# A change to a kernel

A Trainium2 kernel in Tile. Each change is traced through the code before it is run; then its result is given, and at the end why.

## The inputs

From the reference program:

~~~python
D_MODEL = 1024
BATCH = 1
SEQ = 1024
DEPTH = 1
DEC_BATCH = 8
DEC_SEQ = 1
PAST_LEN = 8192
PAGE_SIZE = 128
D_MIX = D_MODEL
GROUP_W = D_MIX // 4
S5_CH = 16
S5_GROUPS = GROUP_W // S5_CH
S5_P = 64
SSD_HEADDIM = 64
SSD_HEADS = GROUP_W // SSD_HEADDIM
SSD_NGROUPS = 2
SSD_N = 64
SSD_CONV = 4
SSD_XBC = GROUP_W + 2 * SSD_NGROUPS * SSD_N
SSD_CHUNK = 64
HG_EXPAND = 64
HG_HEADS = GROUP_W // HG_EXPAND
HG_DV = GROUP_W // HG_HEADS
LB_FLOOR = 1e-30
GLA_HEADS = 4
GLA_DK = GROUP_W // 2 // GLA_HEADS
GLA_DV = GROUP_W // GLA_HEADS
GLA_RANK = 16
GLA_TAU = 16.0
VEC_CHUNK = 32
D_FF = 4 * D_MODEL
EPS = 1e-6
SPLITS = (GROUP_W,
          GROUP_W, SSD_XBC, SSD_HEADS,
          HG_HEADS * HG_EXPAND, HG_HEADS * HG_EXPAND, HG_HEADS * HG_DV, GROUP_W,
          GLA_HEADS * GLA_DK, GLA_HEADS * GLA_DK, GLA_HEADS * GLA_DV, GROUP_W, GLA_RANK)
N_IN = sum(SPLITS)
SPLIT_POINTS = tuple(int(v) for v in np.cumsum(SPLITS)[:-1])
_first_inputs = setup_inputs
~~~

The reference program's inputs, by name, type and shape:

~~~text
x_prompt: float32 [1, 1024, 1024]
x_sample: float32 [8, 1, 1024]
state_s5_re: float32 [1, 8, 16, 64]
state_s5_im: float32 [1, 8, 16, 64]
state_ssd_conv: float32 [1, 8, 3, 512]
state_ssd: float32 [1, 8, 4, 64, 64]
state_hgrn: float32 [1, 8, 4, 64, 64]
state_gla: float32 [1, 8, 4, 32, 64]
norm_mix_g: float32 [1, 1024]
w_in: float32 [1, 1024, 2836]
s5_lam_re: float32 [1, 16, 64]
s5_lam_im: float32 [1, 16, 64]
s5_log_dt: float32 [1, 16]
s5_b_re: float32 [1, 16, 64, 16]
s5_b_im: float32 [1, 16, 64, 16]
s5_c_re: float32 [1, 16, 16, 64]
s5_c_im: float32 [1, 16, 16, 64]
s5_d: float32 [1, 256]
s5_w_glu: float32 [1, 256, 256]
s5_b_glu: float32 [1, 256]
ssd_conv_w: float32 [1, 4, 512]
ssd_conv_b: float32 [1, 512]
ssd_dt_bias: float32 [1, 4]
ssd_a_log: float32 [1, 4]
ssd_d: float32 [1, 4]
ssd_norm_g: float32 [1, 256]
hg_lb_logits: float32 [1, 256]
hg_norm_g: float32 [1, 256]
gla_w_gk2: float32 [1, 16, 128]
gla_b_gk: float32 [1, 128]
gla_norm_g: float32 [1, 64]
w_out: float32 [1, 1024, 1024]
norm_mlp_g: float32 [1, 1024]
w_up: float32 [1, 1024, 4096]
w_down: float32 [1, 4096, 1024]
norm_final_g: float32 [1024]
~~~

## The kernel

This version passes the check below. Parts that the changes do not touch are left out, as marked.

~~~python
import math
from contextlib import ExitStack
import numpy as np
import concourse.bass as bass
import concourse.tile as tile
from concourse import mybir
F32 = mybir.dt.float32
F32R = mybir.dt.float32r
I32 = mybir.dt.int32
AF = mybir.ActivationFunctionType
OP = mybir.AluOpType
T = 1032
TP = 1024
NS = 8
HW = [512, 520]
H0 = [0, 512]
CK = [[(0, 512)], [(0, 260), (260, 520)]]
WM = 520
EPS = 1e-6
MAGIC = 12582912.0
IN_TILES = {
    'u0': 'u', 'u1': 'u',
    'z0': [(256, 384)], 'z1': [(384, 512)],
    'x0': [(512, 640)], 'x1': [(640, 768)], 'x2': [(768, 896)], 'x3': [(896, 1024)],
    'hq0': [(1028, 1156)], 'hq1': [(1156, 1284)],
    'hf0': [(1284, 1412)], 'hf1': [(1412, 1540)],
    'hi0': [(1540, 1668)], 'hi1': [(1668, 1796)],
    'hg0': [(1796, 1924)], 'hg1': [(1924, 2052)],
    'gq0': [(2052, 2180)], 'gk0': [(2180, 2308)],
    'gv0': [(2308, 2436)], 'gv1': [(2436, 2564)],
    'gg0': [(2564, 2692)], 'gg1': [(2692, 2820)],
    'dl': [(2820, 2836), 16, (1024, 1028), 92],
}
IN_ORDER = ['u0', 'u1', 'hi0', 'hi1', 'hf0', 'hf1', 'hq0', 'hq1', 'dl', 'gk0', 'gq0', 'gv0', 'gv1',
            'x0', 'x1', 'x2', 'x3', 'hg0', 'hg1', 'gg0', 'gg1', 'z0', 'z1']
S5_PERM = np.arange(256).reshape(8, 2, 16).transpose(1, 2, 0).reshape(256)
def _layout(items):
    d, o = {}, 0
    for n, w in items:
        d[n] = (o, w)
        o += w
    return d, o
PRM, NPRM = _layout([('g1', 8), ('g2', 8), ('gf', 8), ('cw', 16), ('cb', 4), ('dtb', 4), ('alog', 4),
# ... lines 44 to 46 left out
CST, NCST = _layout([('ident', 128), ('tri', 128), ('mneg', 128), ('o1024', 128), ('bo64', 128), ('o256', 128),
                     ('ones', 128), ('id32', 32), ('sel2', 2), ('sel4', 4)])
def host_consts():
    c = np.zeros((128, NCST), np.float32)
    def put(n, v):
        o, w = CST[n]
        c[:, o:o + w] = v
# ... lines 54 to 71 left out
class Prio:
    def __init__(self, tc, off):
        self.tc, self.off = tc, off
    def __enter__(self):
        self.tc.cur_priority += self.off
    def __exit__(self, *a):
        self.tc.cur_priority -= self.off
def width(ap):
    return int(np.prod(ap.shape[1:]))
class Kern:
    def __init__(self, tc, ctx, I, O):
        self.tc, self.nc, self.ctx, self.I, self.O = tc, tc.nc, ctx, I, O
        self.uid = 0
        self.pe = self.lat = self.dlat = 0.0
    def first(self):
        return Prio(self.tc, -1000000)
    def n(self, s):
        self.uid += 1
        return f"{s}_{self.uid}"
    def b(self, shape, name='t'):
        pool, tag, nb = self.here[:3]
        return pool.tile([128] + list(shape), F32, tag='b' + tag, name=self.n(name), bufs=nb)
    def q8(self, shape, name='t'):
        pool, tag = self.here[:2]
        return pool.tile([128] + list(shape), F32, tag='q' + tag, name=self.n(name), bufs=2)
    def sm(self, shape, tag, dt=F32, bufs=1):
        return self.smp.tile([128] + list(shape), dt, tag=tag, name=self.n(tag), bufs=bufs)
    def px(self, name='px'):
        tags = self.here[3]
        tags.append(tags.pop(0))
        return self.ps.tile([128, 512], F32, tag=tags[0], name=self.n(name), bufs=2)
    def pm(self, name='pm'):
        return self.ps.tile([128, 512], F32, tag='pm', name=self.n(name), bufs=4)
    def prm(self, n):
        o, w = PRM[n]
        return self.PR[:, o:o + w]
    def p5(self, n):
        o, w = PS5[n]
        return self.P5[:, o:o + w]
    def cst(self, n):
        o, w = CST[n]
        return self.CS[:, o:o + w]
    def act(self, out, in_, f=AF.Copy, **k):
        self.lat += 250 + width(out) / 1.2
        return self.nc.scalar.activation(out, in_, f, **k)
    def dve(self, out):
        self.lat += 90 + width(out) / 0.96
    def tt(self, out, a, b_, op=OP.mult):
        self.dve(out)
        return self.nc.vector.tensor_tensor(out, a, b_, op)
    def ts(self, out, a, s1, s2=None, op0=OP.mult, op1=None):
        self.dve(out)
        if s2 is None:
            return self.nc.vector.tensor_scalar(out, a, s1, None, op0=op0)
        return self.nc.vector.tensor_scalar(out, a, s1, s2, op0=op0, op1=op1)
    def stt(self, out, a, s, b_, op0, op1):
        self.dve(out)
        return self.nc.vector.scalar_tensor_tensor(out, a, s, b_, op0=op0, op1=op1)
    def cp(self, out, a):
        self.dve(out)
        return self.nc.vector.tensor_copy(out, a)
    def after(self, inst, other):
        self.tc.add_manual_dep(inst.ins, other.ins.name, mybir.DependencyInfo(mybir.DependencyClass.NoSync, mybir.DependencyReason.DATA),
                               reason='order')
    def mm(self, out, l, r, start=True, stop=True, token=None):
        n, m = width(r), width(l)
        if l.dtype == F32R:
            self.pe += n / 2.4
        elif m > 64:
            self.pe += 426 if n < 128 else 1.7 * n
        else:
            self.pe += max(80, 1.05 * n) if m > 32 else max(34, 0.58 * n)
        i = self.nc.tensor.matmul(out, l, r, start=start, stop=stop)
        if token:
            self.tc.stamp_issue_order_token(i.ins, token)
        return i
    def dma(self, out, in_):
        self.dlat = 3200
        return self.nc.sync.dma_start(out, in_)
    def tr(self, out, in_, k=128, base=0):
        self.pe += 109
        o = CST['ident'][0]
        return self.nc.tensor.transpose(out, in_, self.CS[base:base + k, o + base:o + base + k])
    def split(self, hi, lo, x):
        self.act(hi, x)
        self.tt(lo, x, hi.bitcast(F32), OP.subtract)
    def mixed(self, hf, k, x):
        w = HW[hf]
        if 'dbg' in self.O:
            self.dma(self.O['dbg'][k, :, H0[hf]:H0[hf] + w], x[:, :w])
        if self.M[hf] is None:
            self.dma(self.MX[hf][k], x[:, :w])
            self.stored[hf].append(k)
        else:
            self.mix_split(hf, k, x)
    def mix_split(self, hf, k, x):
        M, w = self.M[hf], HW[hf]
        self.split(M[:, k, :w], M[:, 8 + k, :w], x[:, :w])
    def mix_load(self, hf, ks):
        w = HW[hf]
        for k in ks:
            x = self.mp.tile([128, WM], F32, tag='b', name=self.n('mx'), bufs=13)
            self.dma(x[:, :w], self.MX[hf][k])
            self.mix_split(hf, k, x)
    def wprep(self, src, off=-1000000, parts=1, pool=None, pin=False):
        with Prio(self.tc, off):
            pool, nb = (pool, 4) if pool else (self.wp, 2)
            raw = pool.tile([128, 1024], F32, tag='raw', name=self.n('raw'), bufs=2)
            hi = pool.tile([128, 1024], F32R, tag='hi', name=self.n('hi'), bufs=nb)
            lo = pool.tile([128, 1024], F32R, tag='lo', name=self.n('lo'), bufs=nb)
            for c in range(0, 1024, 1024 // parts):
                c = slice(c, c + 1024 // parts)
                d = self.nc.sync.dma_start(raw[:, c], src[:, c])
                if pin:
                    self.tc.keep_in_program_order(d)
                self.split(hi[:, c], lo[:, c], raw[:, c])
        return hi, lo
    def mm3(self, hf, ps, whi, wlo, xhi, xlo, start, stop):
        for a, (w, x) in enumerate(((whi, xhi), (whi, xlo), (wlo, xhi))):
            for p, (c0, c1) in zip(ps, CK[hf]):
                self.mm(p[:, :c1 - c0], w, x[:, c0:c1], start=start and a == 0, stop=stop and a == 2)
    def rstd(self, out, ssq, newton=True):
        self.act(out, ssq, AF.Ln, bias=self.epsb)
        self.act(out, out, AF.Exp, scale=-0.5)
        if newton:
            n = out.shape[-1]
            t = self.sp.tile([128, 512], F32, tag='nw', name=self.n('nw'), bufs=1)[:, :n]
            self.tt(t, out, out)
            self.stt(t, ssq, EPS, t, OP.add, OP.mult)
            self.ts(t, t, -0.5, 1.5, OP.mult, OP.add)
            self.last = self.tt(out, out, t)
# ... lines 203 to 217 left out
    def drive(self, main, *strands):
        active = [[g, 0.0, None, [], here] for g, here in strands]
        main_ok, main_on, main_here = None, True, (None, None, None, ['px', 'py'])
        while main_on or active:
            can = main_on and (main_ok is None or main_ok())
            ready = [a for a in active if (a[2] is None or a[2]()) and not a[3]]
            a = min(ready, key=lambda a: a[1]) if ready else None
            if a and (a[1] <= self.pe or not can):
                self.pe = max(self.pe, a[1])
                self.lat = self.dlat = 0.0
                a[2], self.here = None, a[4]
                try:
                    r = next(a[0])
                except StopIteration:
                    active.remove(a)
                    for q in active:
                        if a in q[3]:
                            q[3].remove(a)
                            q[1] = max(q[1], self.pe + self.wait())
                    continue
                a[1] = self.pe + self.wait()
                if isinstance(r, list):
                    a[3] = [[g, a[1], None, [], a[4]] for g in r]
                    active += a[3]
                else:
                    a[2] = r
            else:
                assert can, "neither can go on"
                self.here = main_here
                try:
                    main_ok = next(main)
                except StopIteration:
                    main_on = False
    def wait(self):
        return self.lat * 1.5 + self.dlat + 400
    def need(self, hf, *names):
        return lambda: self.done[hf].issuperset(names)
    def setup(self):
        tc, nc, ctx = self.tc, self.nc, self.ctx
        pool = lambda n, **k: ctx.enter_context(tc.tile_pool(name=n, bufs=1, **k))
        self.cpool = pool("cp")
        self.wp = pool("wp")
        self.sp = pool("sp")
        self.hp = pool("hp")
        self.dp = pool("dp", space=bass.MemoryType.DRAM)
        self.ps = pool("ps", space=bass.MemoryType.PSUM)
        self.PR = self.cpool.tile([128, NPRM], F32, name='PR')
        self.CS = self.cpool.tile([128, NCST], F32, name='CS')
        self.MK = self.cpool.tile([128, 80], I32, name='MK')
        with Prio(tc, -4000000):
            nc.sync.dma_start(self.PR, self.I['prm'])
        self.epsb = self.cpool.tile([128, 1], F32, name='epsb')
        nc.vector.memset(self.epsb, EPS)
        self.PJ = [{n: self.dp.tile([64, 1024] if n in ('u0', 'u1') else [128, w], F32, name=f'pj{n}{h}') for n in IN_ORDER}
                   for h, w in enumerate(HW)]
        self.XD = [[self.dp.tile([128, w], F32, name=f'xd{h}{n}') for n in range(8)] for h, w in enumerate(HW)]
        self.MX = [[self.dp.tile([128, w], F32, name=f'mx{h}{n}') for n in range(8)] for h, w in enumerate(HW)]
        self.PJS = [self.dp.tile([128, NS], F32, name=f'pjs{s}') for s in range(2)]
        self.rpool = None
        self.steps = [None, None]
        self.stored = [[], []]
        self.X, self.M, self.done = [None, None], [None, None], [set(), set()]
    def slab(self, name):
        return self.hp.tile([128, 16, WM], F32R, tag='H', name=self.n(name), bufs=1)
    def right(self, name):
        if self.rpool is not None:
            self.rpool.close()
        self.rpool = ExitStack()
        return self.rpool.enter_context(self.tc.tile_pool(name=name, bufs=1, reuse_waits='tile', side='right'))
    def slab_right(self, name):
        return self.right(name).tile([128, 16, WM], F32R, name=name)
    def rows(self, name):
        return self.hp.tile([128, WM], F32, tag='R', name=self.n(name), bufs=2)
    def prep_x(self, hf):
        nc, w = self.nc, HW[hf]
        Hs = self.slab('xB') if hf else self.slab_right('xA')
        self.X[hf] = Hs
        for k in range(8):
            if hf:
                x, sq = (self.sp.tile([128, WM], F32, tag='io', name=self.n(n), bufs=4)[:, :w] for n in ('x', 'sq'))
            else:
                x, sq = (self.b([WM], n)[:, :w] for n in ('x', 'sq'))
            d = nc.sync.dma_start(x, self.I['xT'][k, :, H0[hf]:H0[hf] + w])
            if hf:
                self.tc.keep_in_program_order(d)
            else:
                if k in (0, 2, 4):
                    self.W0.append(self.wprep(self.I['w_in'][k // 2], 0, 1 if k else 2))
            g = self.prm('g1')[:, k:k + 1]
            self.act(Hs[:, k, :w], x, AF.Copy, scale=g)
            with Prio(self.tc, 0 if hf else 500000):
                self.act(sq, x, AF.Square)
            self.stt(Hs[:, 8 + k, :w], x, g, Hs[:, k, :w].bitcast(F32), OP.mult, OP.subtract)
            yield sq
    def sum_rows(self, hf, ps, x, start, stop):
        for p, (c0, c1) in zip(ps, CK[hf]):
            self.mm(p[:, :c1 - c0], self.cst('o1024'), x[:, c0:c1], start, stop)
    def row_factors(self, hf, ps):
        R = self.rows('R')
        for p, (c0, c1) in zip(ps, CK[hf]):
            self.rstd(R[:, c0:c1], p[:, :c1 - c0])
        return R
    def square_factors(self, hf, ssq):
        ps = [self.px() for _ in CK[hf]]
        self.sum_rows(hf, ps, ssq, True, True)
        with self.first():
            return self.row_factors(hf, ps)
    def product(self, hf, wt, Hs):
        hi, lo = wt
        ps = [self.pm() for _ in CK[hf]]
        w = HW[hf]
        for k in range(8):
            s = slice(k * 128, (k + 1) * 128)
            self.mm3(hf, ps, hi[:, s], lo[:, s], Hs[:, k, :w], Hs[:, 8 + k, :w], k == 0, k == 7)
            yield
        return [(p[:, :c1 - c0], c0, c1) for p, (c0, c1) in zip(ps, CK[hf])]
    def inproj(self, hf):
        Hs, pend = self.X[hf], []
        ssq = self.sp.tile([128, WM], F32, tag='ssq', name=self.n('ssq'), bufs=1) if hf == 0 else None
        pr = [self.ps.tile([128, 512], F32, tag='py', name='pr', bufs=2)] if hf == 0 else None
        for i, name in enumerate(IN_ORDER):
            if hf == 0 and 4 <= i < 12:
                with self.first():
                    sq = next(self.px1)
                    if i == 4:
                        self.cp(ssq, sq)
                    else:
                        self.tt(ssq, ssq, sq, OP.add)
            if hf == 0 and i == 16:
                ps = [self.pm() for _ in CK[1]]
                self.sum_rows(1, ps, ssq, True, True)
                with self.first():
                    self.R1 = self.row_factors(1, ps)
            wt = self.W0.pop(0) if self.W0 else self.wprep(self.I['w_in'][i])
            ps = yield from self.product(hf, wt, Hs)
            if i == 1 and hf == 0:
                for k in range(8):
                    self.sum_rows(hf, pr, self.sq0[k], k == 0, k == 7)
                with self.first():
                    self.R0 = self.row_factors(hf, pr)
                self.R0_ins = self.last
                self.done[0].add('R0')
            pend.append((name, ps))
            if hf or i >= 2:
                for a in pend:
                    with self.first():
                        self.spill(hf, self.R1 if hf else self.R0, *a)
                pend = []
    def spill(self, hf, R, name, ps):
        nc, w = self.nc, HW[hf]
        e = self.sp.tile([128, WM], F32, tag='io', name=self.n('ev'), bufs=4)
        if name in ('u0', 'u1'):
            for p, c0, c1 in ps:
                n1 = min(c1, 512)
                a, nn = c0 // 4, (n1 - c0) // 4
# ... lines 373 to 388 left out
        self.done[hf].add(name)
    def get(self, hf, name):
        t = self.b([WM], name)
        self.dma(t[:, :HW[hf]], self.PJ[hf][name])
        return t
    def s5_setup(self):
        nc, P = self.nc, self.p5
        s5 = self.s5p
        self.P5 = s5.tile([128, NPS5], F32, name='P5')
# ... lines 398 to 409 left out
        c1 = 6.28125
# ... lines 411 to 425 left out
        self.L = L = s5.tile([128, 2, 8, 5], F32, name='Lpow')
# ... lines 427 to 462 left out
        def cmul(ore, oim, a_re, a_im, b_re, b_im, t1, t2, neg_im=False):
            self.tt(t1, a_re, b_re)
            self.tt(t2, a_im, b_im)
            self.tt(ore, t1, t2, OP.subtract)
            self.tt(t1, a_re, b_im)
            self.tt(t2, a_im, b_re)
            if neg_im:
                self.stt(oim, t1, -1.0, t2, OP.mult, OP.subtract)
            else:
                self.tt(oim, t1, t2, OP.add)
# ... lines 473 to 476 left out
        W = self.q8([2, 8, 128], 'W')
        self.Q = s5.tile([128, 2, 8, 128], F32, name='Q')
# ... lines 479 to 512 left out
        self.sn, self.cs = s5.tile([128, 8, 128], F32, name='sn'), s5.tile([128, 8, 128], F32, name='cs')
# ... lines 514 to 518 left out
        self.m4 = s5.tile([128, 8], F32, name='m4')
        self.ts(a4, ar, 4.0)
        self.aexp(self.m4, a4, w)
        self.G = s5.tile([128, 2, 8, 128], F32, name='G')
# ... lines 523 to 539 left out
        Kd = self.dp.tile([2, 16, 8, 7, 16], F32, name='Kd')
        z = self.sm([2, 48], 's5z')
        nc.vector.memset(z, 0.0)
        self.nc.gpsimd.dma_start(bass.AP(tensor=Kd.tensor, offset=Kd.offset, ap=[[224, 128], [112, 2], [1, 48]]), z)
# ... lines 544 to 548 left out
        self.TT = s5.tile([128, 8, 128], F32, name='TT')
# ... lines 550 to 556 left out
        self.hc = s5.tile([128, 2, 8], F32, name='hc')
        self.hl = s5.tile([128, 2, 8], F32, name='hl')
        nc.vector.memset(self.hl, 0.0)
        nc.vector.memset(self.hc, 0.0)
    def s5(self, hf):
        nc = self.nc
        ns = 8 * hf
        N = 128 + ns
        yd = self.dp.tile([128, 8, N], F32, name=f'yd{hf}')
        yield self.need(hf, 'u0', 'u1')
        U = self.q8([8, 128 + 2 * ns], 'U')
# ... lines 568 to 576 left out
        Y = self.q8([8, N], 'Y')
# ... lines 578 to 691 left out
    def vtok(self, v):
        V = self.b([4, 128], 'V')
        p = self.px()
        for c in range(4):
            self.tr(p[:, c * 128:(c + 1) * 128], v[:, c * 128:(c + 1) * 128])
        self.act(V, p.rearrange("p (a b) -> p a b", a=4))
        return V
    def srows(self, vs):
        p = self.px()
        for i in range(2):
            self.tr(p[:8, i * 128:(i + 1) * 128], vs[i][:, 512:520])
        s = self.sm([256], 'srow')
        self.act(s[:8], p[:8, :256])
        return s
    def gated(self, hf, nm, q, k, f, vn, Tp, H, sel, state, o_state, p_state, mixi, gn, gates):
        nc = self.nc
        KD = 128 // H
        w = HW[hf]
        vs = [self.get(hf, n) for n in vn]
        S = self.smp.tile([128, Tp, 5, 64], F32, tag=nm + 'S', name=self.n('S'))
# ... lines 712 to 716 left out
        Q = self.q8([Tp, H, 512], 'Q')
        nc.gpsimd.memset(Q, 0.0)
        yield
        V = [self.vtok(v) for v in vs]
        if hf:
            sv = self.dp.tile([8, 256], F32, name=nm + 'sv')
            self.dma(sv, self.srows(vs)[:8])
        pr = []
# ... lines 725 to 737 left out
        D = self.b([16, 32], 'D')
        self.tt(D, self.cst('id32')[:, None, :].to_broadcast([128, 16, 32]), dg[:, :16, None].to_broadcast([128, 16, 32]))
        P = self.q8([16, 128], 'P')
        nc.gpsimd.memset(P, 0.0)
        F = [None] * Tp
        yield [self.levels(t, Tp, H, KD, Q, k[t], f[t], D, P, F) for t in range(Tp)]
        for b_ in range(4):
# ... lines 745 to 767 left out
        for ot in range(2):
# ... lines 769 to 781 left out
        if hf:
            po = self.px('pos')
            sts, qbs = [], []
            for t in range(Tp):
                st, vb = self.b([8, 64], 'st'), self.b([8, 64], 'vb')
                self.dma(st, state[:, t])
                for s in range(H):
                    self.dma(vb[s * KD:(s + 1) * KD], bass.AP(tensor=sv.tensor, offset=sv.offset + (t * H + s) * 64,
                                                              ap=[[0, KD], [256, 8], [1, 64]]))
                qb = self.smp.tile([128, H, 8], F32, tag=nm + 'qb', name=self.n('qb'), bufs=Tp)
                nc.vector.memset(qb, 0.0)
                bc = lambda x: x[t][:, 512:520, None].to_broadcast([128, 8, 64])
                self.tt(st, st, bc(f))
                self.tt(vb, vb, bc(k))
                self.tt(st, st, vb, OP.add)
                self.dma(o_state[:, t], st)
                for s in range(H):
                    r = slice(s * KD, s * KD + KD)
                    self.cp(qb[r, s], q[t][r, 512:520])
                sts.append(st)
                qbs.append(qb)
            yield
            for t in range(Tp):
                for s in range(H):
                    h = t * H + s
                    for b_ in range(8):
                        self.mm(po[64 * (h % 2):64 * (h % 2) + 64, (h // 2) * 8 + b_:(h // 2) * 8 + b_ + 1], sts[t][:, b_],
                                qbs[t][:, s, b_:b_ + 1])
            for ot in range(2):
                self.act(o[ot][:, 512:520], po[:, ot * 8:ot * 8 + 8])
        sq, rs = (self.q8([2, WM], n) for n in ('osq', 'ors'))
        for ot in range(2):
            self.act(sq[:, ot, :w], o[ot][:, :w], AF.Square)
        yield self.need(hf, *gates)
        for ot in range(2):
            for c0, c1 in CK[hf]:
                p = self.px()
                self.mm(p[:, :c1 - c0], self.cst('bo64'), sq[:, ot, c0:c1])
                self.act(rs[:, ot, c0:c1], p[:, :c1 - c0], AF.Ln, bias=self.epsb)
        self.act(rs[:, :, :w], rs[:, :, :w], AF.Exp, scale=-0.5)
        for ot in range(2):
            gt = self.get(hf, gates[ot])
            self.stt(gt[:, :w], o[ot][:, :w], gn[ot], gt[:, :w], OP.mult, OP.mult)
            self.tt(gt[:, :w], gt[:, :w], rs[:, ot, :w])
            self.mixed(hf, mixi + ot, gt)
    def levels(self, t, Tp, H, KD, Q, kt, ft, D, P, F):
        nc = self.nc
# ... lines 829 to 831 left out
        for l in range(7):
# ... lines 833 to 869 left out
            nf = self.smp.tile([128, n2], F32, tag=f'F{l}', name=self.n('F'), bufs=2)
# ... lines 871 to 885 left out
    def hgrn_setup(self):
        lb, t = self.sm([2], 'lb'), self.sm([2], 'lbt')
        lg = self.prm('lbl')
        self.tt(t, lg, lg, OP.subtract)
        self.act(t, t, AF.Exp)
        self.nc.vector.reciprocal(lb, t)
        self.tt(t, t, lb)
        self.tt(lb, t, t, OP.subtract)
        self.lbf, self.ol = self.sm([2], 'lbf'), self.sm([2], 'lbo')
        self.ts(self.lbf, lb, 1e-30, None, OP.max)
        self.ts(self.ol, lb, -1.0, 1.0, OP.mult, OP.add)
    def hgrn(self, hf):
# ... lines 898 to 900 left out
        for i in range(2):
            z = self.get(hf, f'hf{i}')
            sp, sn = self.b([WM], 'sp'), self.b([WM], 'sn')
            self.act(sp[:, :w], z[:, :w], AF.Sigmoid)
# ... lines 905 to 908 left out
            k.append(sn)
        q = [self.get(hf, f'hq{i}') for i in range(2)]
        yield from self.gated(hf, 'hg', q, k, f, ['hi0', 'hi1'], 2, 2, self.cst('sel2'), self.I['st_hg'], self.O['s_hg'], self.O['p_hg'],
                   4, [self.prm('hng')[:, i:i + 1] for i in range(2)], ['hg0', 'hg1'])
    def gla(self, hf):
        w = HW[hf]
        yield self.need(hf, 'dl', 'gq0', 'gk0', 'gv0', 'gv1')
        dl = self.get(hf, 'dl')
        yield
        al, t1 = self.b([WM], 'al'), self.b([WM], 'gt')
        bg = self.prm('bgk')
        for c0, c1 in CK[hf]:
            p = self.px()
            self.mm(p[:, :c1 - c0], self.prm('wgk')[:16], dl[:16, c0:c1])
            self.act(t1[:, c0:c1], p[:, :c1 - c0], AF.Abs, bias=bg)
            self.ts(al[:, c0:c1], p[:, :c1 - c0], bg, 0.0, OP.add, OP.min)
        self.act(t1[:, :w], t1[:, :w], AF.Exp, scale=-1.0)
        self.act(t1[:, :w], t1[:, :w], AF.Ln, bias=1.0)
        self.tt(al[:, :w], al[:, :w], t1[:, :w], OP.subtract)
        self.act(al[:, :w], al[:, :w], AF.Exp, scale=1.0 / 16)
        q = self.get(hf, 'gq0')
        self.ts(q[:, :w], q[:, :w], 32.0 ** -0.5)
        k = self.get(hf, 'gk0')
        yield from self.gated(hf, 'gl', [q], [k], [al], ['gv0', 'gv1'], 1, 4, self.cst('sel4'), self.I['st_gl'], self.O['s_gl'],
                   self.O['p_gl'], 6, [self.prm('gng')] * 2, ['gg0', 'gg1'])
    def ssd_setup(self):
        self.halo = self.smp.tile([128, 4, 3], F32, tag='halo', name='halo')
        self.nc.vector.memset(self.halo, 0.0)
        self.da = self.smp.tile([128, 4], F32, tag='da', name='da')
        self.aexp(self.da, self.prm('alog'), 4)
    def ssd_steps(self, hf):
        nc = self.nc
        yield self.need(hf, 'dl')
        dl = self.get(hf, 'dl')
        yield
        p = self.px()
        for c in range(4):
            self.tr(p[:, c * 4:c * 4 + 4], dl[32:36, c * 128:(c + 1) * 128], 4, 32)
        W = 20
        g = lambda n: self.sm([W], 'dt' + n)
        x = g('x')
        nc.vector.memset(x, 0.0)
        dtb = self.prm('dtb')
        self.tt(x[:, :16].rearrange("p (c h) -> p c h", h=4), p[:, :16].rearrange("p (c h) -> p c h", h=4),
                dtb[:, None, :].to_broadcast([128, 4, 4]), OP.add)
        if hf:
            self.tr(p[:8, 32:36], dl[32:36, 512:520], 4, 32)
            self.tt(x[:8, 16:], p[:8, 32:36], dtb[:8], OP.add)
        nx, e, d, s, s2, y, dt_ = (g(c) for c in 'nedsqyt')
        self.ts(nx, x, -1.0)
        self.tt(nx, nx, x, OP.min)
        self.aexp(e, nx, W)
        self.ts(d, e, 2.0, None, OP.add)
        nc.vector.reciprocal(d, d)
        self.tt(s, e, d)
        self.tt(s2, s, s)
        self.ts(y, s2, 2.0 / 15, 2.0 / 13, OP.mult, OP.add)
        for j in (11, 9, 7, 5, 3, 1):
            self.tt(y, y, s2)
            self.ts(y, y, 2.0 / j, None, OP.add)
        self.tt(y, y, s)
        self.stt(dt_, x, 0.0, y, OP.max, OP.add)
        la = g('l')
        v = lambda t: t.rearrange("p (c h) -> p c h", h=4)
        self.stt(v(la), v(dt_), -1.0, self.da[:, None, :].to_broadcast([128, 5, 4]), OP.mult, OP.mult)
        yield
        p = self.px()
        self.mm(p[:, 0:16], self.cst('tri'), la[:, :16])
        self.mm(p[:, 64:80], self.cst('ones'), la[:, :16])
        cum, tot, wt = g('c'), g('o'), g('w')
        self.cp(cum[:, :16], p[:, 0:16])
        self.cp(tot[:, :16], p[:, 64:80])
        self.tt(wt[:, :16], tot[:, :16], cum[:, :16], OP.subtract)
        self.act(wt[:, :16], wt[:, :16], AF.Exp)
        dec = self.sm([4, 2], 'dec')
        tv = tot[:, :16].rearrange("p (c g s) -> p c g s", g=2, s=2)
        for g_ in range(2):
            r = slice(64 * g_, 64 * g_ + 64)
            self.act(dec[r], tv[r, :, g_], AF.Exp)
        yield
        p = self.px()
        self.tr(p[:16, :128], cum[:, :16])
        cr = self.sm([128], 'cr')
        self.cp(cr[:16], p[:16, :128])
        cd = self.dp.tile([16, 128], F32, name=f'cd{hf}')
        self.dma(cd, cr[:16])
        self.steps[hf] = dt_, la, cum, wt, dec, cd
        self.done[hf].add('steps')
    def ssd(self, hf):
# ... lines 998 to 1025 left out
        X, B, C = xa[:2], xa[2], xa[3]
        dt_, la, cum, wt, dec, cd = self.steps[hf]
        E = self.q8([16, 128], 'E')
        self.dma(E, bass.AP(tensor=cd.tensor, offset=cd.offset, ap=[[0, 128], [1, 2048]]))
# ... lines 1030 to 1041 left out
        S = self.smp.tile([128, 5, 2, 64], F32, tag='ssS', name=self.n('S'))
# ... lines 1043 to 1063 left out
        for g_ in range(2):
# ... lines 1065 to 1072 left out
        for g_ in range(2):
# ... lines 1074 to 1082 left out
        for g_ in range(2):
# ... lines 1084 to 1094 left out
        if hf:
            ds = self.sm([4], 'ds')
            self.act(ds[:8], la[:8, 16:], AF.Exp)
            sr = self.srows(X)
            srv = sr[:8].rearrange("p (h v) -> p h v", v=64)
            self.tt(srv, srv, dt_[:8, 16:, None].to_broadcast([8, 4, 64]))
            sd = self.dp.tile([8, 256], F32, name='ssdv')
            dd = self.dp.tile([8, 4], F32, name='ssdd')
            self.dma(sd, sr[:8])
            self.dma(dd, ds[:8])
            db = self.sm([8, 2], 'sdb')
            for g_ in range(2):
                self.dma(db[64 * g_:64 * g_ + 64], bass.AP(tensor=dd.tensor, offset=dd.offset + g_ * 2, ap=[[0, 64], [4, 8], [1, 2]]))
            pos = [self.px('pos') for _ in range(2)]
            for s_ in range(2):
                st, vb = self.b([8, 64], 'sst'), self.b([8, 64], 'svb')
                self.dma(st, self.I['st_ssd'][:, s_])
                for g_ in range(2):
                    self.dma(vb[64 * g_:64 * g_ + 64], bass.AP(tensor=sd.tensor, offset=sd.offset + (2 * g_ + s_) * 64,
                                                               ap=[[0, 64], [256, 8], [1, 64]]))
                self.tt(st, st, db[:, :, s_:s_ + 1].to_broadcast([128, 8, 64]))
                self.tt(vb, vb, B[:, 512:520, None].to_broadcast([128, 8, 64]))
                self.tt(st, st, vb, OP.add)
                self.dma(self.O['s_ssd'][:, s_], st)
                yield
                for g_ in range(2):
                    r = slice(64 * g_, 64 * g_ + 64)
                    for b_ in range(8):
                        self.mm(pos[g_][64 * s_:64 * s_ + 64, b_:b_ + 1], st[r, b_], C[r, 512 + b_:513 + b_])
            for g_ in range(2):
                self.act(y[g_][:, 512:520], pos[g_][:, :8])
        sq = []
        yield self.need(hf, 'z0', 'z1')
        for g_ in range(2):
            z = self.get(hf, f'z{g_}')
            self.stt(y[g_][:, :w], X[g_][:, :w], self.prm('dsk')[:, g_:g_ + 1], y[g_][:, :w], OP.mult, OP.add)
            self.tt(y[g_][:, :w], y[g_][:, :w], z[:, :w])
            q = self.b([WM], 'ysq')
            self.act(q[:, :w], y[g_][:, :w], AF.Square)
            sq.append(q)
        yield
        rs = self.b([WM], 'yrs')
        for c0, c1 in CK[hf]:
            p = self.px()
            for g_ in range(2):
                self.mm(p[:, :c1 - c0], self.cst('o256'), sq[g_][:, c0:c1], g_ == 0, g_ == 1)
            self.rstd(rs[:, c0:c1], p[:, :c1 - c0], newton=False)
        for g_ in range(2):
            self.stt(y[g_][:, :w], y[g_][:, :w], self.prm('sng')[:, g_:g_ + 1], rs[:, :w], OP.mult, OP.mult)
            self.mixed(hf, 2 + g_, y[g_])
    def sumsq(self, hf, x, n, ssq):
        w = HW[hf]
        if n == 0:
            self.act(ssq[:, :w], x, AF.Square)
        else:
            sq = self.sp.tile([128, WM], F32, tag='io', name=self.n('sq'), bufs=4)
            self.act(sq[:, :w], x, AF.Square)
            self.tt(ssq[:, :w], ssq[:, :w], sq[:, :w], OP.add)
    def outproj(self, hf):
        nc, w = self.nc, HW[hf]
        H2 = self.slab('h2')
        ssq = self.sp.tile([128, WM], F32, tag='ssq', name=self.n('ssq'), bufs=1)
        for n in range(8):
            wt = self.wprep(self.I['w_out'][n])
            x = self.sp.tile([128, WM], F32, tag='io', name=self.n('x2'), bufs=4)[:, :w]
# ... lines 1160 to 1170 left out
    def mlp(self, hf, H2, ssq):
        nc, w = self.nc, HW[hf]
        X2 = self.fp.tile([128, 8, WM], F32, tag='X2', name=self.n('X2'), bufs=1)
        for n in range(8):
            nc.sync.dma_start(X2[:, n, :w], self.XD[hf][n])
        R = None
        for fb in range(8):
            A = []
            for f in range(4):
                wt = self.wprep(self.I['w_up'][fb * 4 + f])
                a = self.fp.tile([128, 2, WM], F32R, tag='a', name=self.n('a'), bufs=4)
                ps = yield from self.product(hf, wt, H2)
                if R is None:
                    R = self.square_factors(hf, ssq)
                with self.first():
                    for p, c0, c1 in ps:
                        r = self.sp.tile([128, WM], F32, tag='io', name=self.n('r'), bufs=4)[:, :c1 - c0]
# ... lines 1188 to 1207 left out
        ssq = self.sp.tile([128, WM], F32, tag='ssq', name=self.n('ssq'), bufs=1)
# ... lines 1209 to 1213 left out
        R = self.square_factors(hf, ssq)
# ... lines 1215 to 1218 left out
    def close(self, A, X2, ssq):
        nc = self.nc
        W = [self.wprep(self.I['w_dn'][7, q], pool=self.late, pin=True) for q in range(4)]
        for c0, c1 in CK[1]:
            for n in range(8):
                hi, lo = W[n // 2]
                p = self.pm()[:, :c1 - c0]
                for f in range(4):
                    s = slice(n % 2 * 512 + f * 128, n % 2 * 512 + f * 128 + 128)
                    for a, (wt, i) in enumerate(((hi, 0), (hi, 1), (lo, 0))):
                        self.mm(p, wt[:, s], A[f][:, i, c0:c1], f == 0 and a == 0, f == 3 and a == 2)
                yield
                x = X2[:, n, c0:c1]
                sq = ssq[:, c0:c1] if n == 0 else self.sp.tile([128, WM], F32, tag='io', name=self.n('sq'), bufs=4)[:, c0:c1]
                with self.first():
                    self.tt(x, p, x, OP.add)
                    self.act(sq, x, AF.Square)
                    if 0 < n < 7:
                        self.tt(ssq[:, c0:c1], ssq[:, c0:c1], sq, OP.add)
                    self.act(x, x, AF.Copy, scale=self.prm('gf')[:, n:n + 1])
            p = self.px()[:, :c1 - c0]
            self.mm(p, self.cst('o1024'), ssq[:, c0:c1], True, False)
            self.mm(p, self.cst('o1024'), sq, False, True)
            with self.first():
                R = self.rows('R')[:, c0:c1]
                self.rstd(R, p)
                for n in range(0, 8, 2):
                    x = X2[:, n:n + 2, c0:c1]
                    self.tt(x, x, R[:, None].to_broadcast([128, 2, c1 - c0]))
                    nc.sync.dma_start(self.O['y'][n:n + 2, :, H0[1] + c0:H0[1] + c1].rearrange("n p c -> p n c"), x)
    def main(self):
        yield from self.inproj(0)
        self.yp = self.right('yp')
        self.done[0].add('yp')
        yield from self.inproj(1)
        yield self.need(0, 'mix')
        a = yield from self.outproj(0)
        self.fp = self.right('fp')
        yield from self.mlp(0, *a)
        yield self.need(1, 'mix')
        self.tc.keep_in_program_order(self.nc.scalar.preload_act_table_set('natural_log_exp_and_others'))
        a = yield from self.outproj(1)
        self.mid.close()
        self.late = self.ctx.enter_context(self.tc.tile_pool(name="late", bufs=1, reuse_waits='tile'))
        yield from self.mlp(1, *a)
    def side(self):
        yield from self.s5_setup()
        self.hgrn_setup()
        self.ssd_setup()
        yield from self.s5(0)
        yield from self.hgrn(0)
        yield from self.ssd(0)
        self.done[0].add('ssd')
        yield from self.s5(1)
        self.s5p_close()
        mb = self.mid.enter_context(self.tc.tile_pool(name="mb", bufs=1, reuse_waits='tile'))
        self.M[1] = mb.tile([128, 16, WM], F32R, name='mixB')
        self.mix_load(1, self.stored[1])
        self.here[3][:] = ['px', 'py']
        yield [self.hgrn(1), self.ssd_steps(1)]
        yield from self.gla(1)
        yield from self.ssd(1)
        self.done[1].add('mix')
    def side2(self):
        yield self.need(0, 'yp')
        self.here[0] = self.yp
        yield from self.ssd_steps(0)
        yield from self.gla(0)
        self.M[0] = self.slab_right('mixA')
        self.mix_load(0, self.stored[0])
        yield self.need(0, 'ssd')
        self.done[0].add('mix')
    def run(self):
        tc = self.tc
        self.setup()
        es = self.ctx
        self.smp = es.enter_context(tc.tile_pool(name="smp", bufs=1))
        self.carry = {n: self.smp.tile([128, t, 64], F32, tag='ca' + n, name='ca' + n) for n, t in (('hg', 2), ('gl', 1), ('ss', 2))}
        self.mid = mid = ExitStack()
        self.mp = mid.enter_context(tc.tile_pool(name="mp", bufs=1))
        e5 = ExitStack()
        self.s5p = e5.enter_context(tc.tile_pool(name="s5p", bufs=1))
        self.s5p_close = e5.close
        here = [self.mp, '', 13, ['px']]
        self.here, self.W0 = here, []
        with Prio(self.tc, -2000000):
            self.sq0 = list(self.prep_x(0))
        self.px1 = self.prep_x(1)
        self.drive(self.main(), (self.side(), here), (self.side2(), [None, 'y', 7, ['py']]))
        self.rpool.close()
OUTS = {
# ... lines 1310 to 1313 left out
def lay_in(d):
    f = np.float32
    A = lambda n: np.asarray(d[n])
    c = np.ascontiguousarray
    out = {}
    x = np.concatenate([A('x_prompt')[0], A('x_sample')[:, 0]], 0)
    out['xT'] = c(x.T.reshape(8, 128, T))
    w = A('w_in')[0]
    tiles = []
    for n in IN_ORDER:
        rs = IN_TILES[n]
        if rs == 'u':
            i = int(n[1])
            t = w[:, S5_PERM[i * 128:(i + 1) * 128]]
        else:
            t = np.concatenate([w[:, r[0]:r[1]] if isinstance(r, tuple) else np.zeros((1024, r), f) for r in rs], 1)
        tiles.append(t.reshape(8, 128, 128).transpose(1, 0, 2).reshape(128, 1024))
    out['w_in'] = c(np.stack(tiles))
    wo = A('w_out')[0]
    wo = np.concatenate([wo[S5_PERM], wo[256:]], 0)
    out['w_out'] = c(wo.reshape(8, 128, 8, 128).transpose(2, 1, 0, 3).reshape(8, 128, 1024))
    out['w_up'] = c(A('w_up')[0].reshape(8, 128, 32, 128).transpose(2, 1, 0, 3).reshape(32, 128, 1024))
    out['w_dn'] = c(A('w_down')[0].reshape(8, 4, 128, 4, 2, 128).transpose(0, 3, 2, 4, 1, 5).reshape(8, 4, 128, 1024))
    out['cst'], out['msk'] = host_consts()
    ch = lambda v, k: v.reshape(k, 128).T
    pr = np.zeros((128, NPRM), f)
    def put(n, v):
        o, wd = PRM[n]
        pr[:, o:o + wd] = v
    put('g1', ch(A('norm_mix_g')[0], 8))
    put('g2', ch(A('norm_mlp_g')[0], 8))
    put('gf', ch(A('norm_final_g'), 8))
    put('cw', A('ssd_conv_w')[0].reshape(4, 4, 128).transpose(2, 1, 0).reshape(128, 16))
    put('cb', ch(A('ssd_conv_b')[0], 4))
    put('dtb', np.broadcast_to(A('ssd_dt_bias')[0], (128, 4)))
    put('alog', np.broadcast_to(A('ssd_a_log')[0], (128, 4)))
# ... lines 1350 to 1354 left out
    put('gng', np.tile(A('gla_norm_g')[0], 2)[:, None])
# ... lines 1356 to 1358 left out
    def put5(n, v):
        o, wd = PS5[n]
        p5[:, o:o + wd] = v
# ... lines 1362 to 1404 left out
def build(tc, I, O):
    with ExitStack() as ctx:
        Kern(tc, ctx, I, O).run()
def kernel(**inputs):
    import concourse.bacc as _bacc
    from concourse.bass_utils import run_bass_kernel_spmd as _run
    nc = _bacc.Bacc("TRN2", target_bir_lowering=False, num_devices=1)
    arrays = {f"in_{k}_dram": v for k, v in lay_in(inputs).items()}
    I = {k[3:-5]: nc.dram_tensor(k, v.shape, mybir.dt.from_np(v.dtype), kind="ExternalInput").ap() for k, v in arrays.items()}
    O = {k: nc.dram_tensor(f"out_{k}_dram", s, F32, kind="ExternalOutput").ap() for k, s in OUTS.items()}
    with tile.TileContext(nc, schedule_with_timeline_sim=True) as tc:
        build(tc, I, O)
    r = _run(nc, [arrays], core_ids=[0])
    return lay_out({k: r.results[0][f"out_{k}_dram"] for k in OUTS})
~~~

## The check

Each version is built for the chip and then run in the instruction-level simulator with its race detector on. The run must end, and the outputs must be finite and agree with the reference within bounds. A version can fail by a data race, a semaphore race, a deadlock, NaN or inf, wrong values, a read of memory that it has not written, or a refusal by the build. The simulator fills memory that was never written with NaN and refuses most reads of bytes that still belong to an earlier tile. Tile gives a tile its slot at its first write; tiles of one tag take their slots in the order in which the code first writes them, while other ready work may be reordered; a deadlock over slots is found when the kernel is built.

## Change 1, to the kernel above

~~~diff
--- before.py
+++ after.py
@@ -29,9 +29,8 @@
     'gq0': [(2052, 2180)], 'gk0': [(2180, 2308)],
     'gv0': [(2308, 2436)], 'gv1': [(2436, 2564)],
     'gg0': [(2564, 2692)], 'gg1': [(2692, 2820)],
-    'dl': [(2820, 2836), 16, (1024, 1028), 92],
 }
-IN_ORDER = ['u0', 'u1', 'hi0', 'hi1', 'hf0', 'hf1', 'hq0', 'hq1', 'dl', 'gk0', 'gq0', 'gv0', 'gv1',
+IN_ORDER = ['u0', 'u1', 'hi0', 'hi1', 'hf0', 'hf1', 'hq0', 'hq1', 'gk0', 'gq0', 'gv0', 'gv1',
             'x0', 'x1', 'x2', 'x3', 'hg0', 'hg1', 'gg0', 'gg1', 'z0', 'z1']
 S5_PERM = np.arange(256).reshape(8, 2, 16).transpose(1, 2, 0).reshape(256)
 def _layout(items):
@@ -266,6 +265,9 @@
         self.MK = self.cpool.tile([128, 80], I32, name='MK')
         with Prio(tc, -4000000):
             nc.sync.dma_start(self.PR, self.I['prm'])
+            self.wdl = self.cpool.tile([128, 8, 32], F32, name='wdl')
+            nc.sync.dma_start(self.wdl, self.I['w_dl'])
+            self.tt(self.wdl, self.wdl, self.prm('g1')[:, :, None].to_broadcast([128, 8, 32]))
         self.epsb = self.cpool.tile([128, 1], F32, name='epsb')
         nc.vector.memset(self.epsb, EPS)
         self.PJ = [{n: self.dp.tile([64, 1024] if n in ('u0', 'u1') else [128, w], F32, name=f'pj{n}{h}') for n in IN_ORDER}
@@ -275,7 +277,7 @@
         self.PJS = [self.dp.tile([128, NS], F32, name=f'pjs{s}') for s in range(2)]
         self.rpool = None
         self.steps = [None, None]
-        self.stored = [[], []]
+        self.stored, self.pdl, self.DL, self.dld = [[], []], [None, None], [None, None], [None, None]
         self.X, self.M, self.done = [None, None], [None, None], [set(), set()]
     def slab(self, name):
         return self.hp.tile([128, 16, WM], F32R, tag='H', name=self.n(name), bufs=1)
@@ -308,7 +310,24 @@
             with Prio(self.tc, 0 if hf else 500000):
                 self.act(sq, x, AF.Square)
             self.stt(Hs[:, 8 + k, :w], x, g, Hs[:, k, :w].bitcast(F32), OP.mult, OP.subtract)
+            if k == 0:
+                dl = self.ps.tile([128, 512], F32, tag='py', name=self.n('dl'), bufs=2)
+            for j in range(4):
+                self.mm(dl[32 * j:32 * j + 32, :128 + (w - 512) * (j == 3)], self.wdl[:, k], x[:, 128 * j:w if j == 3 else 128 * j + 128],
+                        k == 0, k == 7)
+            self.pdl[hf] = dl
             yield sq
+    def spill_dl(self, hf, R):
+        w, dl = HW[hf], self.smp.tile([128, 136], F32, name=f'dl{hf}')
+        for j in range(4):
+            r, c1 = slice(32 * j, 32 * j + 32), w if j == 3 else 128 * j + 128
+            self.tt(dl[r, :c1 - 128 * j], self.pdl[hf][r, :c1 - 128 * j], R[r, 128 * j:c1])
+        nc = self.nc
+        self.DL[hf], self.dld[hf] = dl, self.dp.tile([128, 136], F32, name=f'dld{hf}')
+        nc.gpsimd.dma_start(self.dld[hf][:, :128], dl[:, :128])
+        if hf:
+            nc.gpsimd.dma_start(self.dld[hf][96:112, 128:136], dl[96:112, 128:136])
+        self.done[hf].add('dl')
     def sum_rows(self, hf, ps, x, start, stop):
         for p, (c0, c1) in zip(ps, CK[hf]):
             self.mm(p[:, :c1 - c0], self.cst('o1024'), x[:, c0:c1], start, stop)
@@ -348,14 +367,15 @@
                 self.sum_rows(1, ps, ssq, True, True)
                 with self.first():
                     self.R1 = self.row_factors(1, ps)
+                    self.spill_dl(1, self.R1)
             wt = self.W0.pop(0) if self.W0 else self.wprep(self.I['w_in'][i])
             ps = yield from self.product(hf, wt, Hs)
             if i == 1 and hf == 0:
-                for k in range(8):
-                    self.sum_rows(hf, pr, self.sq0[k], k == 0, k == 7)
+                self.sum_rows(hf, pr, self.sq0, True, True)
                 with self.first():
                     self.R0 = self.row_factors(hf, pr)
-                self.R0_ins = self.last
+                    self.R0_ins = self.last
+                    self.spill_dl(0, self.R0)
                 self.done[0].add('R0')
             pend.append((name, ps))
             if hf or i >= 2:
@@ -802,13 +822,12 @@
                 qbs.append(qb)
             yield
             for t in range(Tp):
+                out = po[64 * t:64 * t + 64, :8 * H].rearrange("p (s b) -> p s b", b=8)
+                for b_ in range(8):
+                    self.mm(out[:, :, b_], sts[t][:, b_], qbs[t][:, :, b_])
                 for s in range(H):
                     h = t * H + s
-                    for b_ in range(8):
-                        self.mm(po[64 * (h % 2):64 * (h % 2) + 64, (h // 2) * 8 + b_:(h // 2) * 8 + b_ + 1], sts[t][:, b_],
-                                qbs[t][:, s, b_:b_ + 1])
-            for ot in range(2):
-                self.act(o[ot][:, 512:520], po[:, ot * 8:ot * 8 + 8])
+                    self.act(o[h // 2][64 * (h % 2):64 * (h % 2) + 64, 512:520], po[64 * t:64 * t + 64, s * 8:s * 8 + 8])
         sq, rs = (self.q8([2, WM], n) for n in ('osq', 'ors'))
         for ot in range(2):
             self.act(sq[:, ot, :w], o[ot][:, :w], AF.Square)
@@ -913,7 +932,10 @@
     def gla(self, hf):
         w = HW[hf]
         yield self.need(hf, 'dl', 'gq0', 'gk0', 'gv0', 'gv1')
-        dl = self.get(hf, 'dl')
+        dl, d = self.b([WM], 'dl'), self.dld[hf]
+        self.dma(dl[:16, :512].rearrange("p (j n) -> p j n", j=4), bass.AP(tensor=d.tensor, offset=d.offset, ap=[[136, 16], [4352, 4], [1, 128]]))
+        if hf:
+            self.dma(dl[:16, 512:520], d[96:112, 128:136])
         yield
         al, t1 = self.b([WM], 'al'), self.b([WM], 'gt')
         bg = self.prm('bgk')
@@ -939,21 +961,19 @@
     def ssd_steps(self, hf):
         nc = self.nc
         yield self.need(hf, 'dl')
-        dl = self.get(hf, 'dl')
-        yield
+        dl = self.DL[hf]
         p = self.px()
-        for c in range(4):
-            self.tr(p[:, c * 4:c * 4 + 4], dl[32:36, c * 128:(c + 1) * 128], 4, 32)
+        self.tr(p[:, :128], dl[:, :128])
         W = 20
         g = lambda n: self.sm([W], 'dt' + n)
         x = g('x')
         nc.vector.memset(x, 0.0)
         dtb = self.prm('dtb')
-        self.tt(x[:, :16].rearrange("p (c h) -> p c h", h=4), p[:, :16].rearrange("p (c h) -> p c h", h=4),
+        self.tt(x[:, :16].rearrange("p (c h) -> p c h", h=4), p[:, :128].rearrange("p (c m) -> p c m", m=32)[:, :, 16:20],
                 dtb[:, None, :].to_broadcast([128, 4, 4]), OP.add)
         if hf:
-            self.tr(p[:8, 32:36], dl[32:36, 512:520], 4, 32)
-            self.tt(x[:8, 16:], p[:8, 32:36], dtb[:8], OP.add)
+            self.tr(p[:8, 128:160], dl[96:128, 128:136], 32, 96)
+            self.tt(x[:8, 16:], p[:8, 144:148], dtb[:8], OP.add)
         nx, e, d, s, s2, y, dt_ = (g(c) for c in 'nedsqyt')
         self.ts(nx, x, -1.0)
         self.tt(nx, nx, x, OP.min)
@@ -1105,7 +1125,12 @@
             db = self.sm([8, 2], 'sdb')
             for g_ in range(2):
                 self.dma(db[64 * g_:64 * g_ + 64], bass.AP(tensor=dd.tensor, offset=dd.offset + g_ * 2, ap=[[0, 64], [4, 8], [1, 2]]))
-            pos = [self.px('pos') for _ in range(2)]
+            pos = self.px('pos')
+            cb = self.sm([2, 8], 'scb')
+            nc.vector.memset(cb, 0.0)
+            for g_ in range(2):
+                r = slice(64 * g_, 64 * g_ + 64)
+                self.cp(cb[r, g_], C[r, 512:520])
             for s_ in range(2):
                 st, vb = self.b([8, 64], 'sst'), self.b([8, 64], 'svb')
                 self.dma(st, self.I['st_ssd'][:, s_])
@@ -1117,12 +1142,11 @@
                 self.tt(st, st, vb, OP.add)
                 self.dma(self.O['s_ssd'][:, s_], st)
                 yield
-                for g_ in range(2):
-                    r = slice(64 * g_, 64 * g_ + 64)
-                    for b_ in range(8):
-                        self.mm(pos[g_][64 * s_:64 * s_ + 64, b_:b_ + 1], st[r, b_], C[r, 512 + b_:513 + b_])
+                out = pos[64 * s_:64 * s_ + 64, :16].rearrange("p (g b) -> p g b", b=8)
+                for b_ in range(8):
+                    self.mm(out[:, :, b_], st[:, b_], cb[:, :, b_])
             for g_ in range(2):
-                self.act(y[g_][:, 512:520], pos[g_][:, :8])
+                self.act(y[g_][:, 512:520], pos[:, g_ * 8:g_ * 8 + 8])
         sq = []
         yield self.need(hf, 'z0', 'z1')
         for g_ in range(2):
@@ -1302,7 +1326,12 @@
         here = [self.mp, '', 13, ['px']]
         self.here, self.W0 = here, []
         with Prio(self.tc, -2000000):
-            self.sq0 = list(self.prep_x(0))
+            for k, sq in enumerate(self.prep_x(0)):
+                if k == 0:
+                    self.sq0 = sq
+                else:
+                    with Prio(self.tc, 500000):
+                        self.tt(self.sq0, self.sq0, sq, OP.add)
         self.px1 = self.prep_x(1)
         self.drive(self.main(), (self.side(), here), (self.side2(), [None, 'y', 7, ['py']]))
         self.rpool.close()
@@ -1329,6 +1358,8 @@
             t = np.concatenate([w[:, r[0]:r[1]] if isinstance(r, tuple) else np.zeros((1024, r), f) for r in rs], 1)
         tiles.append(t.reshape(8, 128, 128).transpose(1, 0, 2).reshape(128, 1024))
     out['w_in'] = c(np.stack(tiles))
+    t = np.concatenate([w[:, 2820:2836], w[:, 1024:1028], np.zeros((1024, 12), f)], 1)
+    out['w_dl'] = c(t.reshape(8, 128, 32).transpose(1, 0, 2))
     wo = A('w_out')[0]
     wo = np.concatenate([wo[S5_PERM], wo[256:]], 0)
     out['w_out'] = c(wo.reshape(8, 128, 8, 128).transpose(2, 1, 0, 3).reshape(8, 128, 1024))
~~~

### Trace

1. Hunks in order.
- `IN_TILES`, `IN_ORDER`: 'dl' leaves, 22 names remain, later indices shift down by one.
- `setup`: new `wdl` [128,8,32], loaded and scaled by `g1`; lists `pdl`, `DL`, `dld`.
- `prep_x`: PSUM tile `dl`, tag 'py' (`bufs=2`), four fp32 matmuls per k. New `spill_dl`: SBUF `dl{hf}` [128,136], DRAM `dld{hf}`.
- `inproj`: `spill_dl(1)` at i == 16, `spill_dl(0)` at i == 1; one `sum_rows` on `sq0`.
- `gated`: sample matmuls merged over s, `po` re-laid.
- `gla`: `dl` gathered from `dld`.
- `ssd_steps`: one transpose of `DL[hf]`, a second at base 96.
- `ssd`: one `pos`, new `cb` [128,2,8].
- `run`: `sq0` becomes a running sum.
- `lay_in`: `w_dl`.

Left out: parts of `gated`, `levels`, `spill`, `ssd` and `run`, and the body of `s5`; their PSUM use is not assumed.

2. `wdl`. Columns 0:16 are `w[:, 2820:2836]`, 16:20 are `w[:, 1024:1028]`, 20:32 zero; layout [p, k, 32]. The old product applied `g` to x (`scale=g`); now `g1[p, k]` scales the weight row and raw `x` streams, the same product. The `tt` has two SBUF inputs at partition 0, both loaded above it.

3. The `dl` matmuls. For j = 0..3 the output is partitions 32j:32j+32, M = 32. Columns: hf=0 all 128; hf=1, j=3: `128 + 8` = 136, rhs `x[:, 384:520]` = 136. Does `start` at k == 0 for j=1 clear the group of j=0 in the same bank? The Trainium skill, "PSUM — Partial Sum Buffer", states that a first matmul clears bits only on the quadrants it writes and that groups in different quadrants are independent. Each j owns one quadrant. All four read partitions 0:128, so they are column tiles of one row tile, at starts 0/32/64/96.

4. `spill_dl` and its readers. `tt` reads one PSUM and one SBUF tensor, on equal partitions; `R[r, 128*j:c1]` has the factor on every partition, as `sum_rows` writes all 128. Written in `dl`: columns 0:128 on all partitions, 128:136 on 96:128 for hf=1. The stores read `dl[:, :128]` and `dl[96:112, 128:136]`, both written. In `gla` the pattern `[[136,16],[4352,4],[1,128]]` has 4352 = 32×136, so it reads row 32j+p, columns 0:128: token 128j+n of rank row p. Largest offset 15×136 + 3×4352 + 127 = 15223 < 17408. Columns 128:136 are read only as `d[96:112, 128:136]`.

5. `ssd_steps`. After `tr(p[:, :128], dl[:, :128])`, p[n, 32c+m] = dl[32c+m, n]; m = 16:20 is the step input of token 128c+n, matching the old p[n, 4c+h]. For hf=1, `dl[96:128, 128:136]` with the identity block at base 96 gives [8,32] in columns 128:160; 128+16 = 144, so `144:148` is right. That transpose and the first are different row tiles into one bank; the first is read by the `tt` written between them, on the same tile.

6. `gated` and `ssd` samples. hg (Tp=2, H=2): `out` is partitions 64t.., column s×8+b, N = 2; `qb` is zero outside head s, so column s holds head t×2+s. The copy for h=1 reads `po[0:64, 8:16]` into `o[0][64:128]`; h=2 reads `po[64:128, 0:8]` into `o[1][0:64]`. gl (Tp=1, H=4): 32 columns on partitions 0:64, h = s. Each matmul has start and stop, and clearing bits leaves data. In `ssd`, `cb` is zeroed and then masked per group, `pos[64s+v, 8g+b]` equals the old `pos[g][64s+v, b]`, and both s_ trips cover 128 partitions. Values agree.

7. `sq0`. Trip k=0 keeps `sq`; trips 1..7 add in place, all on VectorE. Tag 'b' has 13 slots: `sq0` stays, the other `sq` and `x` free after their add, split and four matmuls, none of which needs another 'b' slot. Pressure is lower than with eight live squares.

8. Tag 'py', two slots, in written order. `dl`(0) is first written in `prep_x(0)`, k=0: slot A. `pr` is first written at i == 1: slot B. `row_factors` reads `pr`, `spill_dl(0)` reads `pdl[0]`; both release with no third 'py' tile needed. Old code held one slot here, so this part fits.

9. `dl`(1). `next(self.px1)` at i == 4 takes a 'py' slot. It accumulates through i == 11 and its last reader is `spill_dl(1, self.R1)` at i == 16. `R1` needs 'pm' tiles and the second of two 'R' slots. So from i=4 to i=16 one 'py' slot is free. Who else writes 'py' in that window? `side` has tags `['px']` until after `s5(1)`. `side2` has `['py']` but starts with `yield self.need(0, 'yp')`, and 'yp' is added after `inproj(0)` ends, after i == 16. `main` calls `px()` in `square_factors`, `mlp` and `close`, later. No competitor appears, and `spill_dl(1)` depends on no tile of `side2`.

10. Could the accumulation of `dl`(1) block TensorE or 'io'? `x` and `sq` of hf=1 take 'io' slots (`bufs=4`); `x` now also waits for four matmuls at default priority. Those need the 'py' slot (free since i == 1), `wdl` and `x` itself, and no 'io' or 'pm' slot, so `x` releases. The later `ev` tiles of `spill` follow in written order.

11. Index shift. With 22 names, i = 4..11 still gives eight `next` calls, and i == 16 ('hg0' is 15, 'hg1' 16) lies inside the loop. `W0` holds tiles 0..2, unchanged. `need(hf, 'dl')` is met by `spill_dl`, and `DL[0]` is set before `side2` starts. `pdl[1]` is set before each `yield sq`.

12. Pools and legality. `self.smp` is opened in `run` before `prep_x`, and stays open. Growth per partition: `wdl` 1024 B, `dl0` and `dl1` 544 B each, `scb` 64 B, about 2.2 KiB; the total cannot be formed from the printed lines. PSUM tags stay 4 + 2 + 2 banks. The GpSimd DMAs move SBUF to DRAM without PSUM. `dld` is a pool tile; the raw pattern names `d.tensor`, with both stores traced ahead of the loads, which Tile orders by access history. The ScalarE copies in step 6 move 64 partitions between starts 0 and 64, each operand taking its partitions from dim 0; on a limit for differing starts on ScalarE the Trainium skill does not say, so that stays open as a build risk.

13. Weighing. No printed line gives a fault that is certain. Possible ones, in order: a build refusal over SBUF space, the fp32 column tile at 96, the transpose at base 96 or the shifted copies; then a slot cycle around the long-held `dl`(1). The riskiest new access is that accumulation holding a 'py' bank from i=4 to i=16; `yield self.need(0, 'yp')` keeps the 'py' tiles of `side2` behind `spill_dl(1, self.R1)` in written order. Precision moves from the three-term split to plain fp32, no worse. The forecast is a pass.

Verdict before the run: it passes the check (chance of passing: 66 in 100).

### Result

The version passed the check.

## Why change 1 passed

A near version read memory that it had not written, or went out of bounds:

~~~text
RuntimeError: Attempt to read data for sbuf tensor dl1_1331 (id: 205) accessed memory that's partially uninitialized
~~~

From that version to this one:

~~~diff
--- before.py
+++ after.py
@@ -325,5 +325,7 @@
         nc = self.nc
         self.DL[hf], self.dld[hf] = dl, self.dp.tile([128, 136], F32, name=f'dld{hf}')
-        nc.gpsimd.dma_start(self.dld[hf][:, :w - 384], dl[:, :w - 384])
+        nc.gpsimd.dma_start(self.dld[hf][:, :128], dl[:, :128])
+        if hf:
+            nc.gpsimd.dma_start(self.dld[hf][96:112, 128:136], dl[96:112, 128:136])
         self.done[hf].add('dl')
     def sum_rows(self, hf, ps, x, start, stop):
~~~

The delicate place is the shape of what `spill_dl` writes. The tile `dl` is [128, 136], but its `tt` writes `dl[r, :c1 - 128 * j]`: 128 columns for j = 0, 1, 2, and for j = 3 also 128 at hf=0 but 520 − 384 = 136 at hf=1. Columns 128:136 thus exist only for hf=1, on partitions 96:128.

The stores keep inside that region: `dl[:, :128]`, then `dl[96:112, 128:136]` under `if hf:`. The other readers of those columns, `dl[96:128, 128:136]` in `ssd_steps` and `d[96:112, 128:136]` in `gla`, stay inside it too, and the gather `[[136, 16], [4352, 4], [1, 128]]` reads columns 0:128 only.

The near version stored `dl[:, :w - 384]`. At hf=0 that is 128 columns and sound. At hf=1 it is 136 columns on all 128 partitions, of which 96 × 8 elements were never written. The message names `dl1_1331` as "partially uninitialized", which fits `name=f'dl{hf}'` at hf=1; it names no instruction, and this store is the only line that differs.

The rule comes from the check and the message: a DMA's read must cover only written bytes. On a chip those elements would likely be copied to `dld` and never read again (not run).

The trace in hindsight. Step 4 decided it by listing the written region of `dl` against both stores. Step 11 is false in "'hg0' is 15, 'hg1' 16": 'hg0' is 16 and 'hg1' 17; i == 16 still lies inside the 22 names. Step 8 stands: before the change only `pr` held a 'py' slot there. Step 10 is false in "at default priority": `sq = next(self.px1)` runs under `with self.first():`, so the four matmuls of hf=1 get that offset; its conclusion does not rest on this. Step 1 is false in naming `run` among the parts left out, since `run` is printed whole. The sizes in step 12 add up to 2,176 B, about 2.1 KiB. Step 5 ordered two row-tile transposes into one bank by the `tt` between them, and this stands: Tile serializes two engines' accesses to one bank of a tile, so the second transpose waits for the `tt`, which waits for the first. Step 9 assumed `s5`, `hgrn` and `ssd`, partly left out, take PSUM through `px()`. The result settles the space, build and slot-cycle doubts of steps 12 and 13.

To carry over. When a change packs token blocks onto partition groups and one block is wider than the others, list the written rows and columns per group and per half, and test every store and load of that tile against the list.
